# A change to a kernel

A Trainium2 kernel in raw Bass. Each change is traced through the code before it is run; then its result is given, and at the end why.

## The inputs

From the reference program:

~~~python
D_MODEL = 1024
BATCH = 1
SEQ = 256
DEPTH = 2
PLE_DIM = 256
HEAD_DIM = 128
MIX_WIDTH = D_MODEL
N_HEADS_A = MIX_WIDTH // (2 * HEAD_DIM)
A_QK_DIM = HEAD_DIM // 2
A_V_DIM = HEAD_DIM
N_HEADS_B = MIX_WIDTH // (2 * HEAD_DIM)
N_HEADS_C = MIX_WIDTH // HEAD_DIM
ROPE_THETA = 500000.0
ROPE_FRACTION = 4
QBLK = 128
DILATED_PATTERNS = ((128, 1), (512, 4), (2048, 16))
FORGET_BIAS_INIT = 2.0
RMS_EPS = 1e-6
N_EVEN = (DEPTH + 1) // 2
N_ODD = DEPTH // 2
A_QK_WIDTH = N_HEADS_A * 2 * A_QK_DIM
A_V_WIDTH = N_HEADS_A * A_V_DIM
B_WIDTH = N_HEADS_B * HEAD_DIM
EVEN_IN = 2 * A_QK_WIDTH + A_V_WIDTH + 3 * B_WIDTH + N_HEADS_B + MIX_WIDTH
ODD_IN = 4 * MIX_WIDTH
GRID_W = 64
CTX_LEN = 256
HEAD_DIM_2 = 64
A_HEADS = (D_MODEL // HEAD_DIM_2) // 2
A_KV_HEADS = 2
A_WIDTH = A_HEADS * HEAD_DIM_2
B_HEADS = (D_MODEL // HEAD_DIM_2) // 2
B_WIDTH_2 = B_HEADS * HEAD_DIM_2
DECAY_LORA = 64
ICLR_LORA = 64
GATE_LORA = 128
C_HEADS = D_MODEL // HEAD_DIM_2
C_KV_HEADS = 4
def setup_inputs(seed=0):
    out = dict(first_inputs(seed))
    for name, value in second_inputs(seed + 1).items():
        if name != "x":
            out[name + "_2"] = value
    return out
def setup_inputs(seed=0):
    import zlib
    import numpy as np
    out = dict(_drawn_inputs(seed))
    spreads = {}
    factors = {'norm_g': 4.308,
     'b_forget': 64.0,
     'qn_a': 8.0,
     'kn_a': 8.0,
     'qn_b': 8.0,
     'kn_b': 8.0,
     'lam_q1': 8.0,
     'lam_q2': 2.767,
     'subln_g': 8.0,
     'qn_c': 8.0,
     'kn_c': 8.0,
     'b_mod_2': 11.476,
     'q_gain_2': 64.0,
     'k_gain_2': 64.0,
     'rwkv_w2_2': 5.659,
     'rwkv_a0_2': 3.381,
     'rwkv_a2_2': 2.744,
     'rwkv_k_k_2': 64.0,
     'rwkv_k_a_2': 59.576,
     'rwkv_gn_w_2': 64.0,
     'rwkv_gn_b_2': 64.0,
     'sink_2': 177.449,
     'ctx_2': 5.187,
     'c_ctx_2': 5.608,
     'ffn_in_2': 4.73,
     'ffn_out_2': 4.756,
     'rwkv_r_k_2': 8.0,
     'odd_w_in_2': 8.0,
     'odd_w_out_2': 8.0}
    for name, (base, spread) in spreads.items():
        noise = np.random.default_rng([zlib.crc32(name.encode()), seed]).standard_normal(out[name].shape)
        drawn = base * np.exp(spread * noise) if base else spread * noise
        out[name] = __import__('jax').numpy.asarray(drawn.astype(out[name].dtype))
    for name, factor in factors.items():
        out[name] = (out[name] * factor).astype(out[name].dtype)
    return out
~~~

## The kernel

This version passes the check below. Parts that the changes do not touch are left out, as marked.

~~~python
from contextlib import ExitStack
import numpy as np
import concourse.bass as bass
from concourse import mybir
ALU = mybir.AluOpType
ACT = mybir.ActivationFunctionType
F32 = mybir.dt.float32
F32R = mybir.dt.float32r
I32 = mybir.dt.int32
AX_X = mybir.AxisListType.X
P = 128
D = 1024
KC = D // P
SEQ = 256
CTX = 256
TOK = SEQ + CTX
COLS = 256
TILE = KC * COLS
RING = 3
BANKS = 8
# ... lines 21 to 26 stand in the diff
LAGS_LATE, JOIN_LATE = (0, 2, 4), 5
LAGS_ENTRY, SUM_AT, SECOND_AT = (0, 0, 4), 4, 2
PAIR_LAG = 2
AHEAD = 3
D_FF = 2816
FFC = D_FF // P
# ... lines 33 to 138 left out
    at, out = 0, {}
# ... lines 140 to 144 left out
    for layer in range(2):
# ... lines 146 to 176 left out
        self.slot, self.taken = 0, 0
# ... lines 178 to 184 left out
MIXERS = ({"name": "w_in_even", "out": "w_out_even", "v": (4, 5, 10, 11), "z": (12, 13, 14, 15),
# ... lines 186 to 188 left out
def mixer_halves(layer):
    mixer = MIXERS[layer]
    halves = [("v", tile, m, j) for j, tile in enumerate(mixer["v"]) for m in range(2)]
    for q_tile, k_tile, q, k in mixer["heads"]:
        halves += [("heads", q_tile, m, q + m) for m in range(2)] + [("heads", k_tile, m, k + m) for m in range(2)]
    return halves + [("z", tile, m, 2 * j + m) for j, tile in enumerate(mixer["z"]) for m in range(2)]
# ... lines 195 to 238 left out
    for at, item in enumerate(main + [("none", 0)]):
# ... lines 240 to 259 left out
        self.flat, self.tok, self.gain, self.dim, self.scale, self.rope = flat, tok, gain, dim, scale, rope
def weight_order():
    order = []
# ... lines 263 to 272 left out
        for kind, tile, m, _ in mixer_halves(layer):
# ... lines 274 to 296 left out
    return kind in ("split", "mixed") and tok == TOK
# ... lines 298 to 303 left out
class Half:
    def __init__(self, kind, tile, m, k0, nk, c):
        self.kind, self.tile, self.m, self.k0, self.nk, self.c = kind, tile, m, k0, nk, c
def ffn_halves(order, n):
    halves = []
    for at, (name, which, j) in enumerate(order):
# ... lines 310 to 316 left out
def blend_halves(order, layer):
    halves = []
    for name, j in BLENDS[layer]:
        at = order.index((name, 0, j))
        if name == "w_in_a" and j == 2:
            halves.append(Half("k", at, 0, 0, KC, 0))
        elif name == "w_in_a":
            halves += [Half("q", at, m, 0, KC, 2 * j + m) for m in range(2)]
        elif name == "w_in_r":
            halves += [Half("shift", at, m, 0, KC, 2 * j + m) for m in range(2) if 2 * j + m < 15]
# ... lines 327 to 332 stand in the diff
class Turns:
    def __init__(self):
        self.n = 0
    def next(self):
        self.n += 1
        return (self.n - 1) % BANKS, (self.n - 1) // BANKS
class Tally:
    def __init__(self):
        self.seen = {}
    def __call__(self, name, more):
        before = self.seen.get(name, 0)
        self.seen[name] = before + more
        return before
def build(nc, ins, out):
    order = weight_order()
    with ExitStack() as ctx:
        def sb(name, shape, dt=F32, stack=ctx):
            return stack.enter_context(nc.sbuf_tensor(name, shape, dt))
        sems = {}
        def sem(name):
            if name not in sems:
                sems[name] = ctx.enter_context(nc.semaphore(name))
            return sems[name]
        psum = [ctx.enter_context(nc.psum_tensor(f"bank{b}", [P, 512], F32)) for b in range(BANKS)]
        bank_full = [sem(f"bank_full{b}") for b in range(BANKS)]
        bank_free = [sem(f"bank_free{b}") for b in range(BANKS)]
        slot_loaded = [sem(f"slot_loaded{r}") for r in range(RING)]
        x = sb("x", [P, KC, TOK])
        with ExitStack() as own:
            hn = sb("hn", [P, KC, TOK], F32, own)
        w_hi = sb("w_hi", [P, SPLITS, KC, P], F32R)
        w_lo = sb("w_lo", [P, SPLITS, KC, P], F32R)
# ... lines 365 to 382 left out
        def const(name):
# ... lines 384 to 389 left out
        def phase(name, shapes, stack=None):
            if stack is not None:
                return {n: sb(f"{name}_{n}", s, dt, stack) for n, (s, dt) in shapes.items()}
            with ExitStack() as own:
                return phase(name, shapes, own)
        f = lambda *s: ([P, *s], F32)
# ... lines 396 to 406 stand in the diff
            common = phase("mix", {"const": f(two_n), "small": f(s2_n), "o": f(KC, TOK)}, stack)
            ph3 = phase("rec", {"r": f(4, TOK), "k": f(4, TOK), "v": f(4, TOK), "lora": f(3, TOK), "temps": f(8, TOK),
                                "own": f(4, 2 * TOK), "more": f(8, TOK), "bt1": f(4, TOK),
                                "vt": f(4, 512), "total": f(2, 2, 4, 4)})
            ph2 = phase("mix_in", {"before": f(15, TOK), "x_hi": parts_of_x, "x_lo": parts_of_x, "w_hi": parts_of_w, "w_lo": parts_of_w,
                                   "q": f(4, TOK), "k": f(1, TOK), "v": f(4, P), "pT": f(2, 512)})
# ... lines 413 to 423 left out
        ph5 = phase("ffn", {n: ([P, k, TOK], F32R) for n, k in (("x_hi", KC), ("x_lo", KC), ("h_hi", FFC), ("h_lo", FFC))})
        chunks_of = phase("ffn_in", {"below": f(2 * KC + FFC, TOK), "scaled": f(KC, TOK)})
        ffn_gate, ffn_hidden = sq2, rs2
        squares_of = [sq2[:, 0, :], sq2[:, 1, :], rs2[:, 0, :], rs2[:, 1, :]]
        squares = [squares_of[0]] + [squares_of[1 + (c - 1) % 3] for c in range(1, KC)]
# ... lines 429 to 434 stand in the diff
                return [ph5["h_hi"][:, k:k + 2, :].rearrange("p c (k m) -> p (c k) m", m=P) for k in (at, at + 2)]
            return w_hi[:, n % SPLITS], w_lo[:, n % SPLITS]
        def last_half(n):
# ... lines 438 to 464 left out
        def mixer_steps(layer):
# ... lines 466 to 468 left out
            for g, (_, _, q, k) in enumerate(MIXERS[layer]["heads"]):
                names, dim, rope = ("c", 128, "c") if layer else (("a", 64, "a") if g < 2 else ("b", 128, None))
# ... lines 471 to 651 left out
        def decays(hf):
            sums = [[("sums", d, hf, n) for n in range(5 + d)] for d in range(2)]
            products = [[("decay", d, hf, n) for n in range(6)] for d in range(2)]
# ... lines 655 to 664 left out
        def recurrence_order():
            sums, products = decays(0)
# ... lines 667 to 732 left out
        def _(pe):
# ... lines 734 to 741 left out
            def take_bank():
                b, use = turns.next()
                if use:
                    pe.wait_ge(bank_free[b], use)
                return psum[b], bank_full[b]
            done_tiles, last_product = [0], [0]
            def take_tile():
                n = tile_no[0]
                tile_no[0] += 1
                if done_tiles[0]:
                    b, use = last_product[0] % BANKS, last_product[0] // BANKS
                    pe.wait_ge(bank_full[b], use + 1)
                    pe.nop().then_inc(sem("tile_used"), done_tiles[0])
                    done_tiles[0] = 0
                pe.wait_ge(slot_loaded[n % RING], 16 * (n // RING + 1))
                return ring[n % RING]
            def release_tile(product=None):
                done_tiles[0] += 1
                last_product[0] = turns.n - 1 if product is None else product
            def first(mm):
                if done_tiles[0]:
                    mm.then_inc(sem("tile_used"), done_tiles[0])
                    done_tiles[0] = 0
# ... lines 765 to 814 left out
                pe.wait_ge(sem("normed"), tally.seen.get("normed", 0) - KC * (1 + later) + kc + 1)
# ... lines 816 to 823 left out
                    pe.wait_ge(sem("w_split"), b_w + c + 1)
# ... lines 825 to 841 left out
                            mm.then_inc(sem("w_used"), 1)
# ... lines 843 to 850 left out
                pe.wait_ge(sem("w_split"), out_base[0] + c + 1)
# ... lines 852 to 865 left out
                    mm.then_inc(sem("w_used"), 1)
                return pe.matmul(bank[:, 0:tok], low[:, kc, :], hi, start=False, stop=kc == KC - 1)
            out_base = []
            def project_parts(tok):
# ... lines 870 to 884 left out
                    pe.wait_ge(sem("w_split"), out_base[0] + c + 1)
# ... lines 886 to 888 left out
                def products(c, t, kc, begins):
                    high, low = mixed_half(0)(c)
# ... lines 891 to 897 left out
                        mm.then_inc(sem("w_used"), 1)
# ... lines 899 to 917 left out
            def rates(w, hf, ms):
                taken = [take_bank() for d in range(2)]
# ... lines 920 to 927 left out
            def blend(layer):
# ... lines 929 to 937 left out
                def k_and_values():
                    (bank, full), (v_bank, v_full) = take_bank(), take_bank()
                    keep_busy(bank, WARM_PARTED)
                    pe.wait_ge(sem("w_split"), b_w + 1)
# ... lines 942 to 946 left out
                    def chunk(n, to, half, cols, kc):
                        high, low = mixed_half(layer)(n)
# ... lines 949 to 955 left out
                            mm.then_inc(sem("w_used"), 1)
# ... lines 957 to 973 left out
                                    pe.wait_ge(sem("w_split"), b_w + 2)
# ... lines 975 to 977 left out
                def dense(n):
                    h = halves[n]
                    pe.wait_ge(sem("w_split"), b_w + n + 1)
# ... lines 981 to 985 left out
                    high, low = mixed_half(layer)(n)
# ... lines 987 to 994 left out
                            mm.then_inc(sem("w_used"), 1)
                        mm = pe.matmul(bank[:, :], low[:, kc, :], hi, start=False, stop=kc == KC - 1)
                    mm.then_inc(full, 1)
                def values():
                    w = take_tile()
                    taken = [take_bank() for _ in range(2)]
# ... lines 1001 to 1044 left out
            def head_norms(steps):
                b_sq = tally("qk_squares", sum(st.gain is not None for st in steps))
                b_n = tally("qk_normed", sum(st.rope is not None and st.gain is not None for st in steps))
# ... lines 1048 to 1095 left out
            def attention_pairs(us):
# ... lines 1097 to 1099 left out
                def step(i):
                    if i < n:
                        two = us[2 * i:2 * i + 2]
                        taken = [take_bank() for _ in two]
# ... lines 1104 to 1111 left out
                    if i >= lag + 1:
# ... lines 1113 to 1115 left out
                        for b, use in copied[j]:
                            pe.wait_ge(bank_free[b], use + 1)
# ... lines 1118 to 1126 left out
                    if lag <= i < n + lag:
# ... lines 1128 to 1130 left out
                        for e in range(2):
                            u = us[2 * j + e]
                            bank, full = take_bank()
                            copied[j].append(((turns.n - 1) % BANKS, (turns.n - 1) // BANKS))
                            for kt in range(u.keys // P):
                                mm = pe.transpose(bank[:, kt * P:(kt + 1) * P],
# ... lines 1137 to 1168 stand in the diff
                    wf = s1("w_f").rearrange("p (k c) -> p k c", c=4)
                    for kc in range(KC):
                        mm = pe.matmul(bank[0:4, 0:SEQ], wf[:, kc, :], hn[:, kc, 0:SEQ], start=kc == 0, stop=kc == KC - 1)
                    mm.then_inc(full, 1)
                for what, i in mixer_order(layer):
# ... lines 1174 to 1179 left out
                    elif what == "unit":
# ... lines 1181 to 1185 left out
                        if i == 3:
                            b, use = taken["v"]
                            pe.wait_ge(bank_free[b], use + 1)
                        scores(i)
            def leave(layer):
# ... lines 1191 to 1193 left out
                for c in range(KC):
                    bank, full = take_bank()
                    for kc in range(2):
                        mm = pe.matmul(bank[:, 0:SEQ], ple[:, kc, c * P:(c + 1) * P], pin[:, kc, :],
                                       start=kc == 0, stop=kc == 1)
                        if kc == 0:
# ... lines 1200 to 1239 stand in the diff
                    sum_squares(c, token_parts(SEQ, layer))
            def ffn(layer, which, tok):
                halves = halves_of[2 * layer + which]
                b_h, b_w = tally("hidden", FFC), tally("w_split", len(halves))
# ... lines 1244 to 1250 left out
                taken = [take_bank() for _ in range(2)]
                def enter(n):
                    if n == 2:
                        taken.append(take_bank())
                    pe.wait_ge(sem("w_split"), b_w + n + 1)
# ... lines 1256 to 1258 left out
                def chunk(n, t, cols, kc):
# ... lines 1260 to 1269 left out
                    if n and ends:
                        mm.then_inc(sem("w_used"), 1)
# ... lines 1272 to 1289 left out
                for n, h in enumerate(halves):
                    if n < begun or (ends and h.kind == "out" and h.c >= KC - 2):
                        continue
                    pe.wait_ge(sem("w_split"), b_w + n + 1)
# ... lines 1294 to 1326 left out
                            mm.then_inc(sem("w_used"), 1)
# ... lines 1328 to 1335 left out
                    pe.wait_ge(sem("w_split"), b_w + n + 1)
# ... lines 1337 to 1339 left out
                def products(n, t, kc, used):
# ... lines 1341 to 1348 left out
                        mm.then_inc(sem("w_used"), 1)
# ... lines 1350 to 1372 left out
            def recurrence():
# ... lines 1374 to 1400 left out
                def small(product, h, c):
# ... lines 1402 to 1415 left out
                def step(what, i, *more):
# ... lines 1417 to 1457 left out
                    if what == "products":
# ... lines 1459 to 1474 left out
                        taken = [take_bank() for d in range(2)]
# ... lines 1476 to 1506 left out
                    taken = [take_bank() for d in range(2)]
# ... lines 1508 to 1592 left out
        def _(act):
# ... lines 1594 to 1607 left out
                act.dma_start(ph1["pos_i"][:], ins["positions"]).then_inc(sem("one_in"), 16)
                act.dma_start(ph1["const"][:], ins["one"]).then_inc(sem("one_in"), 16)
                act.dma_start(ph1["small"][:], ins["small_one"]).then_inc(sem("one_in"), 16)
# ... lines 1611 to 1632 left out
                nc.scalar.activation(ph2["x_hi"][:, kc, 0:tok], ph2["o"][:, kc, 0:tok], ACT.Copy).then_inc(sem("o_hi_ready"), 1)
# ... lines 1634 to 1816 left out
            added = [0]
            def split_high(halves, n, used, place=split_half, private=EARLY, slots=SPLITS):
                h = halves[n]
                act.wait_ge(slot_loaded[h.tile % RING], 16 * (h.tile // RING + 1))
                if n >= slots + private:
                    act.wait_ge(sem("w_used"), used + n - slots + 1)
                nc.scalar.activation(place(n)[0][:, 0:h.nk, :], raw_half(h), ACT.Copy).then_inc(sem("w_hi_ready"), 1)
# ... lines 1824 to 1827 left out
                    act.wait_ge(sem("w_used"), used + n - LAST_SPLITS + 1)
                nc.scalar.activation(last_half(n)[0][:, 0:h.nk // 2], raw_last(h), ACT.Copy).then_inc(sem("w_hi_ready"), 1)
            def norm_stage(kind, which, tok, summed):
# ... lines 1831 to 1852 left out
                if kind in ("split", "mixed"):
# ... lines 1854 to 1856 left out
                    x_hi = (ph5 if kind == "split" else mixed[layer])["x_hi"]
# ... lines 1858 to 1875 left out
            def head_norms(steps, ready=None):
                def step(what, i):
# ... lines 1878 to 1881 left out
                    if what == "square":
                        if ready is not None:
                            b, use = ready(i)
                            act.wait_ge(bank_free[b], use + 1)
# ... lines 1886 to 1891 left out
            def attention(us):
# ... lines 1893 to 1895 left out
                def step(i):
                    if i < n:
                        b, use = turns.next()
                    if 2 <= i < n + 2:
                        u = us[i - 2]
                        bank, free = full_bank()
                        nc.scalar.activation(u.bufs["pT"][:, (i - 2) % 2, 0:u.width], bank[:, 0:u.width], ACT.Copy).then_inc(sem("pT_ready"), 1)
                        act.wait_ge(sem("pT_ready"), b_t + i - 1)
                        act.nop().then_inc(free, 1)
                    if i < n:
# ... lines 1906 to 1912 left out
                        last.then_inc(bank_free[b], 1)
                        act.wait_ge(bank_free[b], use + 1)
                        act.nop().then_inc(sem("exp_ready"), 1)
                    if i >= 3:
# ... lines 1917 to 1921 left out
                        nc.scalar.activation(u.dst, bank[p0:p0 + dv, 0:k * P].rearrange("p (k t) -> p k t", k=k),
                                             ACT.Copy).then_inc(free, 1)
                return step, came_out
            def attention_pairs(us):
# ... lines 1926 to 1928 left out
                def step(i):
                    taken = [turns.next() for _ in range(2)] if i < n else []
                    if i >= lag + 1:
# ... lines 1932 to 1937 left out
                        nc.scalar.activation(dst, src, ACT.Copy).then_inc(done, 1)
                    if lag <= i < n + lag:
                        for e in range(2):
                            u = us[2 * (i - lag) + e]
                            bank, free = full_bank()
                            nc.scalar.activation(u.bufs["pT"][:, e, 0:u.keys], bank[:, 0:u.keys], ACT.Copy).then_inc(free, 1)
                    for e, (b, _) in enumerate(taken):
# ... lines 1945 to 1947 left out
                        for k in range(u.parts):
                            last = nc.scalar.activation(u.bufs["p"][:, (2 * i + e) % slots, k * w:(k + 1) * w],
                                                        psum[b][:, k * w:(k + 1) * w], ACT.Exp, bias=stats[:, at, k:k + 1],
# ... lines 1951 to 1956 stand in the diff
                scores, came_out = attention(units)
                def source(i):
                    if i < 8:
# ... lines 1960 to 1967 stand in the diff
                        nc.scalar.activation(ph1["v"][:, m, c * COLS:(c + 1) * COLS], bank[:, 0:COLS], ACT.Copy).then_inc(free, 1)
                    elif kind == "heads":
                        nc.scalar.activation(ph1["q"][:, c, :], bank[:, 0:SEQ], ACT.Copy).then_inc(free, 1)
                    elif h <= SILU_AFTER[layer]:
                        nc.scalar.activation(ph1["z"][:, c, :], bank[:, 0:SEQ], ACT.Copy).then_inc(free, 1)
                        raw.append(h)
# ... lines 1974 to 1981 left out
                def forget():
# ... lines 1983 to 1988 left out
                    nc.scalar.activation(ph1["cum"][0:4, 1, :], ph1["cum"][0:4, 1, :], ACT.Ln, bias=1.0).then_inc(sem("forget_ln"), 1)
                def silu():
                    other_table()
                    b, use = evicted[raw[-1]]
                    act.wait_ge(bank_free[b], use + 1)
# ... lines 1994 to 1996 left out
                for what, i in mixer_order(layer):
# ... lines 1998 to 2005 left out
                    elif what == "silu":
                        silu()
                    elif what != "products":
# ... lines 2009 to 2019 stand in the diff
                    if c >= 4:
                        act.wait_ge(sem("square_added"), added[0] + c - 3)
                    if layer:
                        act.wait_ge(sem("ctx_in"), 16)
                        nc.scalar.activation(squares[c][:, SEQ:TOK], x[:, c, SEQ:TOK], ACT.Square)
                    nc.scalar.activation(squares[c][:, 0:SEQ], hn[:, c, 0:SEQ],
                                         ACT.Square).then_inc(sem("squares"), 2 if layer and c == KC - 1 else 1)
                    if c == KC - 1:
                        added[0] += ADDED
# ... lines 2029 to 2034 stand in the diff
                    nc.scalar.activation(ph1["gate"][:, c % 2, :], bank[:, 0:SEQ], ACT.Sigmoid).then_inc(free, 1)
                    if c == KC - 1:
# ... lines 2037 to 2040 left out
            def ffn(layer, which, tok):
                halves = halves_of[2 * layer + which]
                b_g, b_p, b_u = tally("gate_ready", FFC), tally("product_ready", FFC), tally("w_used", len(halves) - 1)
                other_table()
                act.wait_ge(sem("normed"), tally.seen["normed"])
# ... lines 2046 to 2050 left out
                for n, h in enumerate(halves):
# ... lines 2052 to 2059 left out
                    if h.kind == "gate":
                        bank, free = full_bank()
                        nc.scalar.activation(ffn_gate[:, h.c % 2, 0:tok], bank[:, 0:tok], ACT.Silu).then_inc(sem("gate_ready"), 1)
                        act.wait_ge(sem("gate_ready"), b_g + h.c + 1)
                        act.nop().then_inc(free, 1)
                    elif h.kind == "up":
                        turns.next()
                        act.wait_ge(sem("product_ready"), b_p + h.c + 1)
                        nc.scalar.activation(ph5["h_hi"][:, h.c, 0:tok], ffn_hidden[:, h.c % 2, 0:tok],
                                             ACT.Copy).then_inc(sem("hidden_hi"), 1)
# ... lines 2070 to 2082 left out
                if (layer, which) in ((0, 0), (0, 1)):
                    act.wait_ge(sem("w_used"), b_u + len(halves) - 2)
# ... lines 2085 to 2093 left out
            def fetch_two():
                act.dma_start(ph2["const"][:], ins["two"]).then_inc(sem("two_in"), 16)
                act.dma_start(ph2["small"][:], ins["small_two"]).then_inc(sem("two_in"), 16)
            def fetch_window():
                act.dma_start(ph4["const"][:], ins["win"]).then_inc(sem("window_in"), 16)
            def recurrence():
# ... lines 2100 to 2123 left out
                def step(d, what, i, *more):
# ... lines 2125 to 2147 left out
                    elif what == "inner":
                        lvl, one = more
# ... lines 2150 to 2200 left out
                act.wait_ge(sem("normed"), tally.seen.get("normed", 0))
# ... lines 2202 to 2211 left out
        def _(dve):
# ... lines 2213 to 2303 left out
            def split_low(halves, n, place=split_half):
                h = halves[n]
                if n == 0:
                    split_base[0] = tally("w_hi_ready", len(halves))
                dve.wait_ge(sem("w_hi_ready"), split_base[0] + n + 1)
                high, low = place(n)
                V.tensor_tensor(low[:, 0:h.nk, :], raw_half(h), high[:, 0:h.nk, :].bitcast(F32),
                                ALU.subtract).then_inc(sem("w_split"), 1)
# ... lines 2312 to 2318 left out
                                ALU.subtract).then_inc(sem("w_split"), 1)
# ... lines 2320 to 2334 left out
                                               ALU.mult, ALU.mult).then_inc(sem("normed"), 1)
# ... lines 2336 to 2343 left out
                    V.tensor_tensor(to["x_lo"][:, kc, cols], scaled[:, kc, cols], to["x_hi"][:, kc, cols].bitcast(F32),
                                    ALU.subtract).then_inc(sem("normed"), 1)
# ... lines 2346 to 2390 left out
                V.tensor_tensor(ph2["x_lo"][:, kc, 0:tok], ph2["o"][:, kc, 0:tok], ph2["x_hi"][:, kc, 0:tok].bitcast(F32),
                                ALU.subtract).then_inc(sem("o_split"), 1)
# ... lines 2393 to 2496 left out
            def gated_part(c, t):
# ... lines 2498 to 2502 left out
                added = V.scalar_tensor_tensor(x[:, c, cols], src, modv[:, layer, v, c, t:t + 1], x[:, c, cols], ALU.mult, ALU.add)
# ... lines 2504 to 2588 left out
            def attention_pairs(us):
# ... lines 2590 to 2602 left out
                def rescaled(i):
                    u, at = us[2 * i], 2 * i % 4
                    for b, use in read[i]:
                        dve.wait_ge(bank_free[b], use + 1)
# ... lines 2607 to 2613 left out
                def step(i):
# ... lines 2615 to 2618 left out
                    if i >= lag + 1:
                        u = us[2 * (i - lag - 1)]
                        if u.bufs is ph4:
# ... lines 2622 to 2624 left out
                            V.tensor_tensor(u.dst[1], src, u.dst[0].bitcast(F32), ALU.subtract).then_inc(free, 1)
# ... lines 2626 to 2631 left out
            def mixer(layer):
                halves, units = mixer_halves(layer), mixer_units(layer)
                norms = head_norms(mixer_steps(layer))
# ... lines 2635 to 2642 stand in the diff
                    if kind != "heads":
                        if m == 0:
                            beside[0] = side.take()
                        if beside[0] is not None:
                            modulate(beside[0], [2 * m, 2 * m + 1], ph1["products"])
# ... lines 2648 to 2654 left out
                    link(V.tensor_copy(ph1["pos"][:], ph1["pos_i"][:]))
                    for k, name in enumerate(("freq_a", "freq_c")):
                        cos, sin = ph1["rope"][:, 2 * k, :], ph1["rope"][:, 2 * k + 1, :]
                        link(V.tensor_scalar(sin, ph1["pos"][:], c1(name), None, ALU.mult))
                        link(V.tensor_scalar(ph1["turn"][:], sin, 1.0 / two_pi, magic, ALU.mult, ALU.add))
                        link(V.tensor_scalar(ph1["turn"][:], ph1["turn"][:], -magic, None, ALU.add))
                        for part in (hi, mid, lo):
                            link(V.scalar_tensor_tensor(sin, ph1["turn"][:], -part, sin, ALU.mult, ALU.add))
# ... lines 2663 to 2666 left out
                def forget():
                    turns.next()
                    dve.wait_ge(sem("forget_ln"), 1)
                    cum = ph1["cum"]
# ... lines 2671 to 2694 left out
                for g in range(KC // 2):
                    if 25 + 2 * g <= SILU_AFTER[layer]:
                        dve.wait_ge(sem("z_ready"), b_z + 2 * g + 2)
                    else:
# ... lines 2699 to 2701 left out
                        dve.wait_ge(bank_free[b], use + 1)
                    b, use = came_out[last_unit[g]]
                    dve.wait_ge(bank_free[b], use + 1)
                    o, z = (ph1[name][:, 2 * g:2 * g + 2, :] for name in ("o", "z"))
                    V.tensor_tensor(o, o, z, ALU.mult).then_inc(sem("gated"), 1)
            def leave(layer):
                b_u, b_x = tally("gate_used", KC), tally("x_embedded", KC)
                beside = [None]
                def products(c):
                    if c % 2 == 0:
# ... lines 2712 to 2727 stand in the diff
                    dve.wait_ge(sem("gate_used"), b_u + c + 1)
                    V.tensor_tensor(hn[:, c, 0:SEQ], hn[:, c, 0:SEQ], x[:, c, 0:SEQ], ALU.add).then_inc(sem("x_embedded"), 1)
                    products(c)
                dve.wait_ge(sem("x_embedded"), b_x + KC)
                for c in range(0, KC, 4):
                    link(V.tensor_copy(x[:, c:c + 4, 0:SEQ], hn[:, c:c + 4, 0:SEQ]))
            def ffn(layer, which, tok):
# ... lines 2735 to 2737 left out
                b_g, b_p, b_h = tally("gate_ready", FFC), tally("product_ready", FFC), tally("hidden_hi", FFC)
                def hidden_low(c):
                    dve.wait_ge(sem("hidden_hi"), b_h + c + 1)
                    V.tensor_tensor(ph5["h_lo"][:, c, 0:tok], ffn_hidden[:, c % 2, 0:tok],
                                    ph5["h_hi"][:, c, 0:tok].bitcast(F32), ALU.subtract).then_inc(sem("hidden"), 1)
                for n, h in enumerate(halves):
# ... lines 2744 to 2762 left out
                    elif h.kind == "up":
                        bank, free = full_bank()
                        dve.wait_ge(sem("gate_ready"), b_g + h.c + 1)
# ... lines 2766 to 2788 left out
            def recurrence():
# ... lines 2790 to 2823 left out
                def update(i, kind, d, lvl):
                    inverse = kind == "inverse"
                    parity = d if inverse else 1 - d
                    part = blocks(scan[d]["m"] if inverse else scan[d]["mt"][i % 2], lvl, parity)
                    bank, free = full_bank()
                    link(V.tensor_tensor(part, part, blocks(bank[:, :], lvl, parity), ALU.subtract))
                    dve.nop().then_inc(free, 1)
                    dve.nop().then_inc(sem(f"m_ready{d}" if inverse else f"mt_ready{d}"), 1)
                def step(d, what, i, *more):
# ... lines 2833 to 2864 left out
                    elif what == "inner":
                        lvl, one = more
# ... lines 2867 to 2935 left out
def _by_head(order, width=64):
    return np.concatenate([np.arange(h * width, (h + 1) * width) for h in order])
def _lay_out(i):
# ... lines 2939 to 2951 left out
    order = weight_order()
# ... lines 2953 to 3012 left out
~~~

## The check

Each version is built for the chip and then run in the instruction-level simulator with its race detector on. The run must end, and the outputs must be finite and agree with the reference within bounds. A version can fail by a data race, a semaphore race, a deadlock, NaN or inf, wrong values, a read of memory that it has not written, or a refusal by the build. The simulator fills memory that was never written with NaN and refuses most reads of bytes that still belong to an earlier tile. The race detector takes semaphore waits and drains, with what follows from them, as order. Queue order serves between TensorE's matmuls and transposes, except in the row-tile case below; on another engine it does not order a compute instruction's write after an earlier compute instruction's read, whatever the distance. It also counts as data races, when nothing orders them, two engines on one PSUM bank and 32-partition quadrant, reads included; two matmuls from different row tiles of one tiling mode into one bank and quadrant; and two Pool instructions in which different Q7 cores both read or both write the same 16 partitions, the cores being counted from each operand's start partition. A wait on an engine's compute instruction covers its earlier compute instructions. Most reads of SBUF or PSUM bytes last written under another tensor's name are refused, padding included.

## Change 1, to the kernel above

~~~diff
--- before.py
+++ after.py
@@ -21,6 +21,7 @@
 SPLITS = 2
 LAST_SPLITS = 5
 EARLY = 3
+FIRST_SPLITS, FIRST_AHEAD = 3, 2
 OUT_FIRST = 4
 OUT_BEGUN = 2
 WARM, WARM_PARTED = 9, 5
@@ -327,6 +328,13 @@
         elif j < 5:
             halves += [Half("q", at, m, 0, KC, 2 * j + m) for m in range(2)]
     return halves
+VALUES = 8
+def first_halves(order, layer):
+    name, out = MIXERS[layer]["name"], MIXERS[layer]["out"]
+    halves = [Half(kind, order.index((name, 0, tile)), m, 0, KC, c) for kind, tile, m, c in mixer_halves(layer)[VALUES:]]
+    for kind, at in (("out", order.index((out, 0, 0))), ("gate", order.index(("w_gate", layer, 0)))):
+        halves += [Half(kind, at + c // 2, c % 2, 0, KC, c) for c in range(KC)]
+    return halves
 def out_halves(order, name):
     at = order.index((name, 0, 0))
     return [Half("out", at + c // 2, c % 2, 0, KC, c) for c in range(KC)]
@@ -396,11 +404,16 @@
         parts_of_x, parts_of_w = ([P, KC, TOK], F32R), ([P, SPLITS, KC, P], F32R)
         one_at, one_n = columns({n: CONST_WIDTH[n] for n in CONST_GROUPS["one"]})
         s1_at, s1_n = columns(SMALL_ONE)
-        ph1 = phase("one", {
-            "const": f(one_n), "small": f(s1_n), "pos_i": ([P, SEQ], I32), "pos": f(SEQ),
-            "rope": f(4, SEQ), "turn": f(SEQ),
-            "q": f(16, SEQ), "v": f(2, D), "z": f(KC, SEQ), "o": f(KC, SEQ), "cum": f(3, SEQ),
-            "s": f(2, 512), "p": f(3, 512), "pT": f(2, 512), "gate": f(2, SEQ), "products": f(2, TOK)})
+        first_x, first_w = ([P, KC, SEQ], F32R), ([P, FIRST_SPLITS, KC, P], F32R)
+        with ExitStack() as stack:
+            ph1 = phase("one", {
+                "x_hi": first_x, "x_lo": first_x, "w_hi": first_w, "w_lo": first_w,
+                "const": f(one_n), "small": f(s1_n), "pos_i": ([P, SEQ], I32), "pos": f(SEQ),
+                "rope": f(4, SEQ), "turn": f(SEQ),
+                "v": f(2, D), "z": f(KC, SEQ), "o": f(KC, SEQ), "cum": f(3, SEQ),
+                "p": f(3, 512), "pT": f(2, 512), "gate": f(2, SEQ), "products": f(2, TOK)}, stack)
+            ph1.update(phase("one", {"q": f(16, SEQ)}))
+            ph1.update(phase("one", {"o_hi": first_x, "o_lo": first_x}))
         two_at, two_n = columns({n: CONST_WIDTH[n] for n in CONST_GROUPS["two"]})
         s2_at, s2_n = columns(SMALL_TWO)
         with ExitStack() as stack:
@@ -429,6 +442,10 @@
         halves_of = [ffn_halves(order, n) for n in range(4)]
         parts_of = [blend_halves(order, layer) for layer in range(2)]
         parts_out, window_halves = out_halves(order, "w_out_2e"), out_halves(order, "w_out_2o")
+        halves_first = [first_halves(order, layer) for layer in range(2)]
+        o_parts = ph1["o_hi"], ph1["o_lo"]
+        def first_half(n):
+            return ph1["w_hi"][:, n % FIRST_SPLITS], ph1["w_lo"][:, n % FIRST_SPLITS]
         def split_half(n):
             if n < EARLY:
                 at = 1 + 4 * n
@@ -1137,32 +1154,53 @@
                                                   u.bufs["p"][:, (2 * j + e) % slots, kt * P:(kt + 1) * P], ident)
                             mm.then_inc(full, 1)
                 return step
+            first_base = [0]
+            def split_products(layer, n, x_hi, x_lo, wait_part):
+                h = halves_first[layer][n]
+                pe.wait_ge(sem("w_split"), first_base[0] + n + 1)
+                tile_no[0] = h.tile + 1
+                if h.m == 1:
+                    release_tile()
+                bank, full = take_bank()
+                high, low = first_half(n)
+                for kc in range(KC):
+                    if wait_part:
+                        wait_part(kc)
+                    mm = pe.matmul(bank[:, 0:SEQ], high[:, kc, :], x_hi[:, kc, :], start=kc == 0, stop=False)
+                    if kc == 0:
+                        first(mm)
+                    mm = pe.matmul(bank[:, 0:SEQ], high[:, kc, :], x_lo[:, kc, :], start=False, stop=False)
+                    if kc == 0 and n > 0:
+                        mm.then_inc(sem("w_used"), 1)
+                    mm = pe.matmul(bank[:, 0:SEQ], low[:, kc, :], x_hi[:, kc, :], start=False, stop=kc == KC - 1)
+                mm.then_inc(full, 1)
             def mixer(layer):
                 halves, units = mixer_halves(layer), mixer_units(layer)
                 norms, scores = head_norms(mixer_steps(layer)), attention(units)
                 done = {name: tally(name, n) for name, n in (("heads_roped", (4, 8)[layer]), ("heads_plain", (6, 0)[layer]))}
                 taken = {}
+                first_base[0] = tally("w_split", len(halves_first[layer]))
                 def dense(h):
                     kind, tile, m, c = halves[h]
+                    if h >= VALUES:
+                        split_products(layer, h - VALUES, ph1["x_hi"], ph1["x_lo"], h == VALUES and wait_split)
+                        return
                     if m == 0:
                         taken["tile"] = take_tile()
                     w = taken["tile"]
                     bank, full = take_bank()
-                    if kind == "v":
-                        taken["v"] = (turns.n - 1) % BANKS, (turns.n - 1) // BANKS
+                    taken["v"] = (turns.n - 1) % BANKS, (turns.n - 1) // BANKS
                     for kc in range(KC):
                         wait_normed(kc)
-                        if kind == "v":
-                            mm = pe.matmul(bank[:, 0:COLS], hn[:, kc, m * P:(m + 1) * P],
-                                           w[:, kc * COLS:(kc + 1) * COLS], start=kc == 0, stop=kc == KC - 1)
-                        else:
-                            mm = pe.matmul(bank[:, 0:SEQ], w[:, kc * COLS + m * P:kc * COLS + (m + 1) * P],
-                                           hn[:, kc, 0:SEQ], start=kc == 0, stop=kc == KC - 1)
+                        mm = pe.matmul(bank[:, 0:COLS], hn[:, kc, m * P:(m + 1) * P],
+                                       w[:, kc * COLS:(kc + 1) * COLS], start=kc == 0, stop=kc == KC - 1)
                         if kc == 0:
                             first(mm)
                     mm.then_inc(full, 1)
                     if m == 1:
                         release_tile()
+                def wait_split(kc):
+                    pe.wait_ge(sem("hn_split"), KC * layer + kc + 1)
                 def forget():
                     bank, full = take_bank()
                     pe.wait_ge(sem("one_in"), 48)
@@ -1200,40 +1238,15 @@
                             first(mm)
                     mm.then_inc(full, 1)
                 release_tile()
-                b_g = tally("gated", KC // 2)
-                added = []
+                def wait_output(kc):
+                    pe.wait_ge(sem("outputs_split"), KC // 2 * layer + kc // 2 + 1)
+                def wait_sum(kc):
+                    pe.wait_ge(sem("sums_split"), KC * layer + kc + 1)
+                at = len(halves_first[layer]) - 2 * KC
                 for c in range(KC):
-                    if c % 2 == 0:
-                        w = take_tile()
-                    added.append((turns.n % BANKS, turns.n // BANKS))
-                    bank, full = take_bank()
-                    m = c % 2
-                    for kc in range(KC):
-                        if c == 0:
-                            pe.wait_ge(sem("gated"), b_g + kc // 2 + 1)
-                        mm = pe.matmul(bank[:, 0:SEQ], w[:, kc * COLS + m * P:kc * COLS + (m + 1) * P],
-                                       ph1["o"][:, kc, :], start=kc == 0, stop=kc == KC - 1)
-                        if kc == 0:
-                            first(mm)
-                    mm.then_inc(full, 1)
-                    if m:
-                        release_tile()
+                    split_products(layer, at + c, *o_parts, c == 0 and wait_output)
                 for c in range(KC):
-                    if c % 2 == 0:
-                        w = take_tile()
-                    bank, full = take_bank()
-                    m = c % 2
-                    for kc in range(KC):
-                        if c == 0:
-                            b, use = added[kc]
-                            pe.wait_ge(bank_free[b], use + 1)
-                        mm = pe.matmul(bank[:, 0:SEQ], w[:, kc * COLS + m * P:kc * COLS + (m + 1) * P],
-                                       x[:, kc, 0:SEQ], start=kc == 0, stop=kc == KC - 1)
-                        if kc == 0:
-                            first(mm)
-                    mm.then_inc(full, 1)
-                    if m:
-                        release_tile()
+                    split_products(layer, at + KC + c, ph1["x_hi"], ph1["x_lo"], c == 0 and wait_sum)
                     if c == 2:
                         sum_squares(0, token_parts(SEQ, layer))
                 for c in range(ADDED, KC):
@@ -1951,6 +1964,9 @@
                                                         accum_out=stats[:, at, 2 + k:3 + k])
                         last.then_inc(bank_free[b], 1)
                 return step
+            first_used = [0]
+            def first_weight(layer, n):
+                split_high(halves_first[layer], n, first_used[0], first_half, 0, FIRST_SPLITS)
             def mixer(layer):
                 halves, units = mixer_halves(layer), mixer_units(layer)
                 evicted, raw = {}, []
@@ -1960,8 +1976,15 @@
                         return evicted[9 + 2 * i]
                     return came_out[3 if i == 8 else 7]
                 norms = head_norms(mixer_steps(layer), source)
+                first_used[0] = tally("w_used", len(halves_first[layer]) - 1)
+                b_n = tally.seen["normed"] - KC
+                for kc in range(KC):
+                    act.wait_ge(sem("normed"), b_n + kc + 1)
+                    nc.scalar.activation(ph1["x_hi"][:, kc, :], hn[:, kc, 0:SEQ], ACT.Copy).then_inc(sem("hn_hi_ready"), 1)
                 def dense(h):
                     kind, tile, m, c = halves[h]
+                    if h + FIRST_AHEAD >= VALUES:
+                        first_weight(layer, h + FIRST_AHEAD - VALUES)
                     bank, free = full_bank()
                     evicted[h] = (turns.n - 1) % BANKS, (turns.n - 1) // BANKS
                     if kind == "v":
@@ -2009,11 +2032,26 @@
                         norms(what, i)
             def leave(layer):
                 b_u, b_x = tally("gate_used", KC), tally("x_embedded", KC)
+                at = len(halves_first[layer]) - 2 * KC
+                first_weight(layer, at + 2)
+                for g in range(KC // 2):
+                    act.wait_ge(sem("gated"), KC // 2 * layer + g + 1)
+                    nc.scalar.activation(o_parts[0][:, 2 * g:2 * g + 2, :], ph1["o"][:, 2 * g:2 * g + 2, :],
+                                         ACT.Copy).then_inc(sem("outputs_hi"), 1)
                 for c in range(KC):
                     bank, free = full_bank()
                     nc.scalar.activation(hn[:, c, 0:SEQ], bank[:, 0:SEQ], ACT.Copy).then_inc(free, 1)
+                def sum_high(c):
+                    b, use = came[c]
+                    act.wait_ge(bank_free[b], use + 1)
+                    nc.scalar.activation(ph1["x_hi"][:, c, :], x[:, c, 0:SEQ], ACT.Copy).then_inc(sem("sums_hi"), 1)
+                came = []
                 for c in range(KC):
-                    turns.next()
+                    if c:
+                        first_weight(layer, at + c + 2)
+                        sum_high(c - 1)
+                    came.append(turns.next())
+                sum_high(KC - 1)
                 other_table()
                 def embedded(c):
                     act.wait_ge(sem("x_embedded"), b_x + c + 1)
@@ -2029,6 +2067,8 @@
                 for c in range(KC):
                     if c == 3:
                         take_sums(token_parts(SEQ, layer))
+                    if c + 2 < KC:
+                        first_weight(layer, at + KC + c + 2)
                     bank, free = full_bank()
                     if c >= 2:
                         act.wait_ge(sem("gate_used"), b_u + c - 1)
@@ -2635,8 +2675,14 @@
                 scores, came_out = attention(units)
                 evicted, beside = {}, [None]
                 b_z = tally("z_ready", SILU_AFTER[layer] - 23)
+                for kc in range(KC):
+                    dve.wait_ge(sem("hn_hi_ready"), KC * layer + kc + 1)
+                    V.tensor_tensor(ph1["x_lo"][:, kc, :], hn[:, kc, 0:SEQ], ph1["x_hi"][:, kc, :].bitcast(F32),
+                                    ALU.subtract).then_inc(sem("hn_split"), 1)
                 def dense(h):
                     kind, tile, m, c = halves[h]
+                    if h + FIRST_AHEAD >= VALUES:
+                        split_low(halves_first[layer], h + FIRST_AHEAD - VALUES, first_half)
                     evicted[h] = turns.next()
                 def products(h):
                     kind, _, m, _ = halves[h]
@@ -2712,16 +2758,33 @@
                         beside[0] = side.take()
                     if beside[0] is not None:
                         modulate(beside[0], [2 * (c % 2), 2 * (c % 2) + 1], ph1["products"])
+                at = len(halves_first[layer]) - 2 * KC
+                split_low(halves_first[layer], at + 2, first_half)
+                for g in range(KC // 2):
+                    dve.wait_ge(sem("outputs_hi"), KC // 2 * layer + g + 1)
+                    V.tensor_tensor(o_parts[1][:, 2 * g:2 * g + 2, :], ph1["o"][:, 2 * g:2 * g + 2, :],
+                                    o_parts[0][:, 2 * g:2 * g + 2, :].bitcast(F32), ALU.subtract).then_inc(sem("outputs_split"), 1)
+                def sum_low(c):
+                    dve.wait_ge(sem("sums_hi"), KC * layer + c + 1)
+                    V.tensor_tensor(ph1["x_lo"][:, c, :], x[:, c, 0:SEQ], ph1["x_hi"][:, c, :].bitcast(F32),
+                                    ALU.subtract).then_inc(sem("sums_split"), 1)
                 held = [turns.next() for c in range(KC)]
                 for c in range(KC):
+                    if c:
+                        split_low(halves_first[layer], at + c + 2, first_half)
                     bank, free = full_bank()
                     V.tensor_tensor(x[:, c, 0:SEQ], bank[:, 0:SEQ], x[:, c, 0:SEQ], ALU.add).then_inc(free, 1)
+                    if c:
+                        sum_low(c - 1)
                     products(c)
+                sum_low(KC - 1)
                 for c in range(KC):
                     if c == 3:
                         take_sums(token_parts(SEQ, layer))
                     if 1 <= c - 2:
                         add_square(c - 2, TOK if layer else SEQ, KC + layer)
+                    if c + 2 < KC:
+                        split_low(halves_first[layer], at + KC + c + 2, first_half)
                     for b, use in (held[c], turns.next()):
                         dve.wait_ge(bank_free[b], use + 1)
                     V.tensor_tensor(hn[:, c, 0:SEQ], hn[:, c, 0:SEQ], ph1["gate"][:, c % 2, :], ALU.mult).then_inc(sem("gate_used"), 1)
~~~

### Trace

1. The diff in order.
   - Constants: `FIRST_SPLITS, FIRST_AHEAD = 3, 2`.
   - `first_halves` lists the mixer halves from index 8 on, then 8 "out" and 8 "gate" halves.
   - `ph1` gains `x_hi`, `x_lo`, `w_hi`, `w_lo`, loses `s`, and lays `q` and `o_hi`/`o_lo` over one another.
   - `first_half(n)` picks weight slot n % 3.
   - PE: `split_products` waits `w_split`, increments `w_used`, takes banks and releases tiles. `mixer` and `leave` use it; waits on `gated` and `added` go, `hn_split`, `outputs_split` and `sums_split` come.
   - ACT: `first_weight`, copies into `x_hi` and `o_hi`, `sum_high`.
   - DVE: `split_low` calls, `x_lo`, `o_lo`, `sum_low`.

2. Space. `x_hi` and `x_lo` take 8 × 256 × 4 = 8 KiB each, and `w_hi` and `w_lo` 3 × 8 × 128 × 4 = 12 KiB each: 40 KiB more, less 4 KiB for `s`. With the rest of `ph1` (50 KiB printed) and `q` (16 KiB) that is 106 KiB plus const and small. The printed recurrence phase needs 94 KiB plus a 16 KiB `o`, 110 KiB plus its own const and small. A new maximum is therefore not shown; the full total cannot be formed.

3. Do `o_hi`/`o_lo` overwrite `q` while it is in use? `phase` without a stack closes its own stack, so the two groups share 16 KiB. ACT writes `o_hi` only in `leave`, after its `attention` steps have met the last full bank. Those product matmuls follow every score matmul on PE, whose MATMULs complete in program order according to the Trainium skill page on TensorE. The reads of `q` are over, and `o_hi` is written under its own name before PE reads it. Closed.

4. Half counts. v gives 4 × 2 = 8 halves. `q` has 16 columns and z starts at index 24 (`25 + 2 * g <= SILU_AFTER`), so heads give 16 and z gives 8, total 32. `first_halves` holds 24 + 8 + 8 = 40. In `leave`, `at = 40 - 16 = 24`.

5. Semaphore bases. PE tallies 40 for `w_split`; DVE increments it once per half. ACT tallies `len - 1` = 39 for `w_used`; PE increments it under `if kc == 0 and n > 0`, 39 times. When half k has run its second matmul, the count is base + k. The counts agree.

6. Slot reuse. `split_high` waits `used + n - slots + 1` if `n >= slots + private`, here n >= 3 and a wait for base + n - 2. Slot n % 3 was last read by half n - 3. The count n - 2 says that half n - 2 has begun, hence that half n - 3 is over. For n = 3 this is 1: half 1 has begun and half 0 is finished. The overwrite is safe, but the wait requires half n - 2 to have *begun*, not merely half n - 3 to have ended.

7. First trips in `mixer`. ACT's `dense(6)` calls `first_weight(0)` and `dense(7)` calls 1, without a wait for `w_used`. `dense(8)` calls 2. `dense(9)` calls 3 and needs `w_used` >= 1, from PE's h = 9 (half 1), whose weight was split at h = 7. PE needs only that and a bank. Middle: `dense(20)` calls 12, needs 10, half 10 is h = 18. Last: `dense(31)` calls 25, needs 23, half 23 is h = 31, whose weights were split at `dense(29)`. It reads `x_hi`/`x_lo`, ready since the mixer's start. In each case ACT asks only for a half that can run. Closed for the mixer.

8. First trip in `leave`. ACT begins with `first_weight(layer, at + 2)`, n = 26. Its wait is base + 26 - 3 + 1 = base + 24. Can PE give the 24th increment? It comes from half 24, on the second matmul of kc = 0. Half 24 is `split_products(layer, at + 0, *o_parts, c == 0 and wait_output)`. Before its first matmul `wait_part(0)` runs `pe.wait_ge(sem("outputs_split"), KC // 2 * layer + kc // 2 + 1)`, in layer 0 a wait for 1.

9. Who raises `outputs_split`? DVE, after `dve.wait_ge(sem("outputs_hi"), KC // 2 * layer + g + 1)`. Before that loop DVE also runs `split_low(halves_first[layer], at + 2, first_half)`, which waits for the 27th `w_hi_ready`, given only by ACT's n = 26 copy. And who raises `outputs_hi`? ACT's loop `for g in range(KC // 2)`, which stands after `first_weight(layer, at + 2)` in the same function.

10. The ring: ACT at n = 26 waits for `w_used` base + 24; PE's half 24 waits for `outputs_split` 1; DVE waits for ACT's `w_hi_ready` 27 and then `outputs_hi` 1; ACT gives neither until its wait passes. Could another increment fill the count? PE's halves 1 to 23 give exactly 23, and later ones are queued behind half 24. Could the ACT instructions overtake? The Trainium skill's PSUM page calls the ScalarE queue strict FIFO, so the `o_hi` copies stay behind the blocked wait. Could `private` remove the wait? It is passed as 0 and slots as 3, and 26 >= 3. Could a base be off by one? In layer 0 step 5's counts agree, provided no unseen user of `w_used` precedes; one with consistent tallies would shift both sides equally. The ring holds.

11. Remaining places, briefly. In the out loop, `first_weight(at + 3)` needs half 25 begun, which needs half 24's inputs, its own weights and a bank, so it would run. `sum_high(0)` waits on DVE's free of bank c = 0, given before DVE's `sum_low(0)`. It stands after the n = 27 weight split, which DVE takes up after the outputs are split. For the gate halves, n = 34 needs half 32 begun, and half 32 needs `sums_split` 1. ACT gives `sum_high(0)` to `sum_high(7)` before that call, so no second ring shows there. The `x_hi` overwrite by the sums follows the DVE frees that follow out-half matmuls, later than PE's z reads of `x_hi`.

12. Weighing. No race or build refusal is shown by the printed lines. The wait in step 8 is met in layer 0's `leave` on every schedule, before any output exists. The forecast is that ACT, PE and DVE stop there for ever: a deadlock.

Verdict before the run: it deadlocks (chance of passing: 3 in 100).

### Result

The version deadlocked.

~~~text
DeadlockException: Deadlock detected!
simulate(): machine quiescent with 25 timeline(s) still parked — deadlock:
  core 0 I-18235: parked on SemWait { wait: SyncWait { sync_type: semaphore, id: 140, ant_name: Some("w_used"), wait_mode: sem_ge_imm, wait_value: Some(24), wait_reg: None }, receive_overhead_ns: 8 }
  core 0 I-1840: parked on SemWait { wait: SyncWait { sync_type: semaphore, id: 113, ant_name: Some("bank_free5"), wait_mode: sem_ge_imm, wait_value: Some(11), wait_reg: None }, receive_overhead_ns: 12 }
  core 0 I-22374: parked on SemWait { wait: SyncWait { sync_type: semaphore, id: 186, ant_name: Some("w_hi_ready"), wait_mode: sem_ge_imm, wait_value: Some(27), wait_reg: None }, receive_overhead_ns: 7 }
[cut]
~~~

## Trying a fix

Steps 8 to 10 find ACT at `w_used` 24 and DVE at `w_hi_ready` 27, but give PE a different wait. The message parks one timeline on `bank_free5` 11, most likely PE in `take_bank`, at turn 11 * 8 + 5 = 93; the other parked timelines are cut. `split_products` calls `take_bank` before `wait_part`. In `leave`, PE takes eight banks for the PLE products, so half 24 wants the first of them back. Only ACT's copy into `hn` frees it, and that copy stands behind `first_weight(layer, at + 2)`. Moving that call past the `o_hi` loop alone would leave this second ring. A repair must put ACT's half 26 after the output parts and the PLE copies, and DVE's `split_low` of it after `outputs_split`, still before the sums. No other printed call is misplaced this way.

~~~diff
--- before.py
+++ after.py
@@ -2034,5 +2034,4 @@
                 b_u, b_x = tally("gate_used", KC), tally("x_embedded", KC)
                 at = len(halves_first[layer]) - 2 * KC
-                first_weight(layer, at + 2)
                 for g in range(KC // 2):
                     act.wait_ge(sem("gated"), KC // 2 * layer + g + 1)
@@ -2042,4 +2041,5 @@
                     bank, free = full_bank()
                     nc.scalar.activation(hn[:, c, 0:SEQ], bank[:, 0:SEQ], ACT.Copy).then_inc(free, 1)
+                first_weight(layer, at + 2)
                 def sum_high(c):
                     b, use = came[c]
@@ -2760,9 +2760,9 @@
                         modulate(beside[0], [2 * (c % 2), 2 * (c % 2) + 1], ph1["products"])
                 at = len(halves_first[layer]) - 2 * KC
-                split_low(halves_first[layer], at + 2, first_half)
                 for g in range(KC // 2):
                     dve.wait_ge(sem("outputs_hi"), KC // 2 * layer + g + 1)
                     V.tensor_tensor(o_parts[1][:, 2 * g:2 * g + 2, :], ph1["o"][:, 2 * g:2 * g + 2, :],
                                     o_parts[0][:, 2 * g:2 * g + 2, :].bitcast(F32), ALU.subtract).then_inc(sem("outputs_split"), 1)
+                split_low(halves_first[layer], at + 2, first_half)
                 def sum_low(c):
                     dve.wait_ge(sem("sums_hi"), KC * layer + c + 1)
~~~

Half 24 then finds its weights split, its bank freed by the first PLE copy and `outputs_split` raised, so it gives `w_used` 24. Half 26 is still split before half 27 on ACT and DVE, so counts and slots stay as they were, and no space is added. The remaining risk is what the first deadlock hid: the gate loop around `sum_squares(0)`, the early ffn slots laid over `ph1`, and layer 1. A pass is more likely than not. Chance of passing: 70 in 100.

The patched version passed the check.

The pass confirms that the two moves, ACT's and DVE's, together break the ring, and that the gate loop and layer 1, which the forecast feared, run in both layers. It does not show who was parked on `bank_free5`, nor either move alone; the patched version was not run on a chip. The try's "must" asks for more than the ring does: half 24 raises `w_used` at kc = 0, so ACT's call needs only the first `o_hi` copy and the first PLE copy before it, and DVE's only the first `outputs_split`. The patch cures the fault and adds no wait. It gives up splitting half 26 before the output parts and the PLE copies.

## Why change 1 failed

The deciding rule is queue order: the Trainium skill's PSUM page calls ScalarE's queue strict FIFO, so a copy that PE needs cannot pass a blocked wait ahead of it. Before the change, ACT's `leave` split no weights, so its PLE copies waited on no later product. DVE's move is needed by the same rule: its wait for half 26's copy stood before `outputs_split`. A chip would hang too.

The trace in hindsight. The forecast was right, and steps 8 to 10 decided it. Step 10, "PE's half 24 waits for `outputs_split` 1", is false for this run: `take_bank` stands before `wait_part`, and the bank is freed only by ACT's first PLE copy, behind the blocked wait, so PE stops there. Step 7, "`dense(20)` calls 12, needs 10, half 10 is h = 18", is false: 20 + 2 - 8 = 14, which needs 12, and half 12 is h = 20. The conclusion there is unchanged. The parked values 24 and 27 settle the doubt about bases: both are zero in layer 0. The pass of the patched version settles the unformed space total of step 2, since its buffers are the same.

To carry over. When a producer is moved ahead with slot reuse waits, name the consumer that gives the awaited count and list every wait before it, bank takes included. Check that none needs, directly or through another engine, an instruction queued behind the new wait.
